# A change to a kernel

A Trainium2 kernel in raw Bass. Each change is traced through the code before it is run; then its result is given, and at the end why.

## The inputs

From the reference program:

~~~python
D_MODEL = 1024
BATCH = 1
SEQ = 256
DEPTH = 1
PLE_DIM = 256
MOBA_HEADS = 8
MOBA_HEAD_DIM = D_MODEL // 16
MOBA_WIDTH = MOBA_HEADS * MOBA_HEAD_DIM
MOBA_BLOCK = 256
MOBA_TOPK = 3
MOBA_Q_CHUNK = 64
RET_HEADS = 4
RET_HEAD_DIM = D_MODEL // 8
RET_WIDTH = RET_HEADS * RET_HEAD_DIM
RET_CHUNK = 256
MIX_WIDTH = MOBA_WIDTH + RET_WIDTH
IN_PROJ_WIDTH = 3 * MOBA_WIDTH + 4 * RET_WIDTH
SEQ_PAD_MULTIPLE = 256
D_FF = 2816
CONV_WIDTH = 3
RMS_EPS = 1e-6
GN_EPS = 1e-5
CHUNK = 64
EPS = 1e-6
ROPE_THETA = 10000.0
A_HEADS = 8
A_DK = 64
A_DV = 64
CONV_K = 4
B_HEADS = 8
B_KV_HEADS = 2
B_HD = 64
IDX_HEADS = 8
IDX_HD = 64
TOPK_MAX = 256
N_GROUPS = 4
EXPERTS_PER_GROUP = 4
N_EXPERTS = N_GROUPS * EXPERTS_PER_GROUP
TOPK_IN_GROUP = 2
D_EXPERT = 256
A_QK_W = A_HEADS * A_DK
A_V_W = A_HEADS * A_DV
B_Q_W = B_HEADS * B_HD
B_KV_W = B_KV_HEADS * B_HD
CONV_W = 2 * A_QK_W + A_V_W
D_IN = sum(n for _, n in IN_SPLITS)
_drawn_inputs = setup_inputs
def setup_inputs(seed=0):
    out = dict(first_inputs(seed))
    for name, value in second_inputs(seed + 1).items():
        if name != "x":
            out[name + "_2"] = value
    return out
def setup_inputs(seed=0):
    import zlib
    import numpy as np
    out = dict(_drawn_inputs(seed))
    spreads = {}
    factors = {'ret_norm': 3.156,
     'conv_b': 2.995,
     'ple_norm': 20.898,
     'b_gate_2': 8.0,
     'a_norm_g_2': 13.444,
     'b_router_group_2': 40.295,
     'b_router_expert_2': 20.314,
     'final_norm_g_2': 8.005,
     'norm2_g_2': 3.646}
    for name, (base, spread) in spreads.items():
        noise = np.random.default_rng([zlib.crc32(name.encode()), seed]).standard_normal(out[name].shape)
        drawn = base * np.exp(spread * noise) if base else spread * noise
        out[name] = jnp.asarray(drawn.astype(out[name].dtype))
    for name, factor in factors.items():
        out[name] = (out[name] * factor).astype(out[name].dtype)
    return out
~~~

## The kernel

This version passes the check below. Parts that the changes do not touch are left out, as marked.

~~~python
from contextlib import ExitStack
import numpy as np
import concourse.bass as bass
from concourse import mybir
from concourse.alu_op_type import AluOpType as ALU
F32 = mybir.dt.float32
F32R = mybir.dt.float32r
I32 = mybir.dt.int32
ACT = mybir.ActivationFunctionType
AX_X = mybir.AxisListType.X
P = 128
S = 256
# ... lines 13 to 30 left out
N_CONSTANT_LOADS = 7
# ... lines 32 to 72 left out
def feature_block(w):
    return [w[:, f * P:(f + 1) * P].reshape(-1, P, P).transpose(1, 0, 2).reshape(P, -1) for f in range(w.shape[1] // P)]
def token_block(w):
    return [w[2 * q * P:(2 * q + 2) * P].reshape(2, P, -1).transpose(1, 0, 2).reshape(P, -1) for q in range(4)]
def row_block(w):
    return [w[q * P:(q + 1) * P] for q in range(w.shape[0] // P)]
# ... lines 79 to 170 left out
CON_KEPT = CON["dist"].start
# ... lines 172 to 233 left out
def program(nc, weights, smalls, x_in, p_in, vec_in, rows, con_in, slot_in, sel_in, pos_in, out):
    ctx = ExitStack()
    with ctx:
        made = {}
        def sem(name):
            if name not in made:
                made[name] = ctx.enter_context(nc.semaphore(name))
            return made[name]
# ... lines 242 to 248 left out
        h_lo = sb("h_lo", KD * S, F32R)
        g_hi = sb("g_hi", KD * S, F32R)
        g_lo = sb("g_lo", KD * S, F32R)
# ... lines 252 to 256 left out
        h_hi, h_lo, g_hi, g_lo = (x[:, :].rearrange("p (k s) -> p k s", s=S) for x in (h_hi, h_lo, g_hi, g_lo))
# ... lines 258 to 265 left out
        con = sb("con", CON_KEPT)
# ... lines 267 to 278 left out
        bank = [ctx.enter_context(nc.psum_tensor(f"bank{i}", [P, 512], F32)) for i in range(8)]
        ident = con[:, CON["ident"]]
# ... lines 281 to 336 left out
        y_hi, y_lo = (x.rearrange("p (t n) -> p t n", t=TILES) for x in (slot_hi, slot_lo))
        slot_hi, slot_lo = (x.rearrange("p (t k c) -> p k t c", t=TILES, c=P) for x in (slot_hi, slot_lo))
        one_hot = rounded("one_hot", work_at, 2 * TILES * D, NT * SLOTS).rearrange("p (t n) -> p t n", t=NT)
        one_hot_t = rounded("one_hot_t", work_at, 2 * TILES * D + NT * SLOTS, TILES * S).rearrange("p (t n) -> p t n", t=TILES)
        slot_silu, slot_act = e_act[:, 0:S], e_act[:, S:2 * S]
        spare = nc.alloc_sbuf_tensor_at("spare", [P, 4 * QUARTER], F32, offset=h_at)
        final_squares = spare[:, 0:NT * D].rearrange("p (t n) -> p t n", t=NT)
        root_row, root_wide = work[:, ARENA - 1280:ARENA - 1024], work[:, ARENA - 1536:ARENA - 1280]
        root_wide = root_wide.rearrange("p (t n) -> p t n", t=NT)
        root_rows = root_row.unsqueeze(1).broadcast_to([P, 2, S])
        def slot_raw(h):
            r = h % SLOT_RING
            if r < RING // 2:
                half = (N_HALVES + r) % (RING // 2)
                return raw[:, 2 * half * QUARTER:2 * (half + 1) * QUARTER]
            if r < RING // 2 + 2:
                return spare[:, (r - RING // 2) * 2 * QUARTER:(r - RING // 2 + 1) * 2 * QUARTER]
            return tok[:, :]
        def slot_quarter(i):
            return slot_raw(i // 2)[:, i % 2 * QUARTER:(i % 2 + 1) * QUARTER]
        tok_hi = [x[:, 4:8, :].rearrange("p k s -> p (k s)") for x in (g_hi, g_lo)]
        tok_lo = [rounded(f"tok_lo{t}", tok_at, t * D, D) for t in range(NT)]
        def slot_column(name):
            return slot_con[:, SLOT_CON[name]]
        place, moved, spot = (slot_route[:, 8 * i:8 * i + 8].rearrange("p (t n) -> p t n", t=NT) for i in range(3))
        slot_number, many = slot_route[:, 24:26], slot_route[:, 26:30]
        many_of = slot_route[:, 84:92].rearrange("p (t n) -> p t n", t=NT)
        overflow = slot_route[:, 30:31]
        overflow_group = slot_route[:, 31:32].bitcast(I32)
        comb_slots = slot_route[:, 32:64].rearrange("p (t e) -> p t e", t=NT)
        slot_weight = slot_route[:, 64:64 + 4 * TILES].rearrange("p (t e) -> p t e", t=TILES)
        e_act = e_act.rearrange("p (b n) -> p b n", b=2)
        (norm_row2,) = carve(ARENA - D, D)
        comb, comb_t = comb.rearrange("p (t e) -> p t e", t=NT), comb_t[0:N_EXPERTS, :]
        small_tok = sb("small_tok", NT * 24)[:, :].rearrange("p (t n) -> p t n", t=NT)
        (beta, beta_root, beta_half, decay_g, index_w, soft_a, soft_b) = (
# ... lines 373 to 378 stand in the diff
        best = sb("best", NT * 8)
        root_bias = sb("root_bias", 2)
        eps = sb("eps", 4)
        def routes(at, n):
            return route[:, at:at + n].rearrange("p (t n) -> p t n", t=NT)
        logits, keys, first, second, masked = (routes(64 * i, NT * n) for i, n in enumerate((20, 16, 16, 16, 16)))
        group_one, group_exp, second_exp = routes(320, 8), routes(328, 8), route[:, 336:338]
        group_max, group_sum, best_key, top, top2, w_first, w_second = (route[:, 340 + 2 * i:342 + 2 * i] for i in range(7))
        def bank_part(i, at, c):
            return bank[i][:, at:at + 4 * c].rearrange("p (m c) -> p m c", c=c)
        def delta_slot(half, run):
            n = 0 if half == DELTA_START - 1 else half - DELTA_START
            if half != DELTA_START and 0 <= n < len(DELTA_SLOTS):
                run(n, *DELTA_SLOTS[n])
        def chunk_rows(c):
            return slice(CHUNK * (c % 2), CHUNK * (c % 2 + 1))
        block = ctx.enter_context(nc.Block())
        def ring(q):
            return slice(q % RING * QUARTER, (q % RING + 1) * QUARTER)
        def pair(u):
            return bank[2 * (u % 2)], bank[2 * (u % 2) + 1]
        @block.sync
        def _(sp):
            for t in range(NT):
                sp.dma_start(x3[:, t, :], x_in[t * P:(t + 1) * P, :]).then_inc(sem("x_loaded"), 16)
            def load_half(half, slot):
                src = weights[bass.ds(half, 1), :, :].rearrange("a p n -> (a p) n")
                sp.dma_start(raw[:, 2 * slot * QUARTER:(2 * slot + 2) * QUARTER], src)\
                    .then_inc(sem(f"half_loaded{slot}"), 16)
            for half in range(3):
                load_half(half, half)
            with sp.Fori(0, N_HALVES // 3 - 1) as i:
                for slot in range(3):
                    sp.wait_ge(sem("lo_done"), i * 6 + 2 * slot + 2)
                    load_half(i * 3 + (3 + slot), slot)
            for half in range(N_HALVES - N_HALVES % 3, N_HALVES):
# ... lines 415 to 457 left out
        def _(act_e):
            for dst, src in ((ident, con_in[:, CON["ident"]]), (vec[:, :], vec_in)):
                act_e.dma_start(dst, src).then_inc(sem("first_constants"), 16)
            def load_constants():
                for dst, src in ((con[:, P:CON_KEPT], con_in[:, P:CON_KEPT]), (con1, con_in[:, CON_KEPT:]),
                                 (small_raw[:, :], smalls), (p_raw, p_in)):
                    act_e.dma_start(dst, src).then_inc(sem("constants_loaded"), 16)
                act_e.dma_start(turns.bitcast(I32), pos_in.partition_broadcast(P)).then_inc(sem("positions_loaded"), 16)
                for name in ("router_b", "a_log", "dt_bias"):
                    act_e.dma_start(row[:, ROW[name]], rows[name].partition_broadcast(P))\
                        .then_inc(sem("constants_loaded"), 16)
# ... lines 469 to 489 left out
            def second_squares():
                nc.scalar.activation(tok3[:, 1, :], x3[:, 1, :], ACT.Square, scale=D ** -0.5, accum_out=stat[:, 1:2])\
                    .then_inc(sem("second_squares"), 1)
                second_squares.count += 1
                act_e.wait_ge(sem("second_squares"), second_squares.count)
                act_e.wait_ge(sem("first_squares"), second_squares.count)
                nc.scalar.activation(stat[:, 2:4], stat[:, 0:2], ACT.Sqrt, bias=eps[:, 0:1]).then_inc(sem("norm_rooted"), 1)
            second_squares.count = 0
# ... lines 498 to 501 left out
                                         scale=v(gain, k)).then_inc(sem("h_hi_done"), 1)
# ... lines 503 to 509 left out
                                         scale=v(gain, k)).then_inc(sem("h_hi_done" if t else "first_h_hi"), 1)
# ... lines 511 to 744 left out
            for q in range(4 * B_IQ, 4 * B_WOUT2):
                tick = q - 4 * B_IQ
                if tick == 2:
                    act_e.wait_ge(sem("constants_loaded"), 16 * N_CONSTANT_LOADS)
# ... lines 749 to 893 left out
        def _(pe):
            mm = nc.tensor.matmul
            def three(dst, w, h, start, stop, weight_stationary):
                passes = ((0, 0), (0, 1), (1, 0)) if weight_stationary else ((0, 0), (1, 0), (0, 1))
                for n, (i, j) in enumerate(passes):
                    a, b = (w[i], h[j]) if weight_stationary else (h[j], w[i])
                    ins = mm(dst, a, b, start=start and n == 0, stop=stop and n == 2, skip_group_check=True)
# ... lines 901 to 910 left out
            def feature_quarter(n, q, dst, h=(h_hi, h_lo), norm=None, middle=None):
# ... lines 912 to 917 left out
                        pe.wait_ge(sem("h_lo_done"), KD * norm + k + 1)
# ... lines 919 to 936 left out
            def token_project(b, u, h=(h_hi, h_lo), beside=lambda f: None, norm=None):
# ... lines 938 to 941 left out
                        pe.wait_ge(sem("h_lo_done"), KD * norm + 2 * f + 2)
                    token_quarter(4 * b + f, u, f, h)
            def token_half(q, u, f, t):
# ... lines 945 to 947 left out
                for j in range(2):
                    k = 2 * f + j
                    ins = three(pair(u)[t][:, :], [x[:, j, :] for x in w],
                                [x[:, k, t * P:(t + 1) * P] for x in (h_hi, h_lo)], k == 0, k == KD - 1, False)
# ... lines 952 to 969 left out
            def spread_root(n, to):
                i = ROOT_ROWS.index(n)
                pe.wait_ge(sem("root_widened"), NT * i + NT)
                for t in range(NT):
                    ins = mm(bank[to][:, t * P:(t + 1) * P], root_wide[:, t, :], ident, start=True, stop=True)
                ins.then_inc(sem("root_spread"), 1)
            def half_quarter(n, q, dst, ks, norm):
                w = [x.rearrange("p (k c) -> p k c", c=P) for x in quarter(q)]
                for k in ks:
                    pe.wait_ge(sem("h_lo_done"), KD * norm + k // 2 * 2 + 2)
                    ins = three(dst, [x[:, k, :] for x in w], [x[:, k, :] for x in (h_hi, h_lo)], k == 0, k == KD - 1, True)
# ... lines 981 to 996 left out
            def scores(n, q3, k3, kf):
                f, at = n % HEADS // 2, HD * (n % 2)
                if n >= 2:
                    pe.wait_ge(sem("negated_ready"), 2 * (n - 1))
                for t in range(NT):
                    ins = mm(bank[4 + n % 2][:, t * P:t * P + (t + 1) * P], q3[at:at + HD, f, t * P:(t + 1) * P],
                             k3[at:at + HD, kf(f), 0:(t + 1) * P], start=True, stop=True)
                ins.then_inc(sem("scores_ready"), 1)
            def turn_p(n):
                p = moba_p[:, n % 2 * 384:(n % 2 + 1) * 384]
                pe.wait_ge(sem("p_ready"), 2 * n + 2)
                if n >= 2:
                    pe.wait_ge(sem("head_stored"), 2 * (n - 1))
                for i in range(3):
                    ins = nc.tensor.transpose(bank[6 + n % 2][:, i * P:(i + 1) * P], p[:, i * P:(i + 1) * P], ident)
                ins.then_inc(sem("p_turned"), 1)
            def head_out(n, v3, at):
                pt = moba_pt[:, n % 2 * 384:(n % 2 + 1) * 384]
                o = bank[6 + n % 2]
                pe.wait_ge(sem("pt_ready"), n + 1)
                mm(o[:, 384:448], pt[:, 0:P], v3[:, 0, at:at + HD], start=True, stop=True)
                mm(o[:, 448:512], pt[:, P:2 * P], v3[:, 0, at:at + HD], start=True, stop=False)
                mm(o[:, 448:512], pt[:, 2 * P:384], v3[:, 1, at:at + HD], start=False, stop=True)\
                    .then_inc(sem("head_out"), 1)
            def ret_scores(h):
                if h == 0:
                    pe.wait_ge(sem("negated_ready"), 2 * HEADS)
                elif h >= 2:
                    pe.wait_ge(sem("ret_s_ready"), 2 * (h - 1))
                s = bank[4 + h % 2]
                mm(s[:, 0:S], rk[:, h, 0:P], rq[:, h, :], start=True, stop=True)
                mm(s[:, S:384], rk[:, h, P:S], rq[:, h, P:S], start=True, stop=True).then_inc(sem("ret_scores"), 1)
            def ret_out(h):
                s = ret_s[:, h % 2 * 384:(h % 2 + 1) * 384]
                o = bank[6 + h // 2][:, h % 2 * S:(h % 2 + 1) * S]
                if h == 0:
                    pe.wait_ge(sem("head_stored"), 2 * HEADS)
                    await_read(5)
                pe.wait_ge(sem("ret_s_ready"), 2 * h + 2)
                e = slice(h * P, (h + 1) * P)
# ... lines 1037 to 1047 stand in the diff
            token_project(B_MV, 2)
            def beside_first(tick):
                if tick == 0:
                    await_read(0)
                    await_read(1)
                if 1 <= tick <= HEADS:
                    turn_p(tick - 1)
                if tick < HEADS:
                    scores(tick, mq, mk, lambda f: f)
                if tick == 2:
                    await_read(2)
                if 2 <= tick < HEADS + 2:
                    head_out(tick - 2, mv, HD * (tick - 2))
                if tick == 10:
                    await_read(3)
                    await_read(4)
                    ret_scores(0)
                if tick == 11:
                    ret_scores(1)
                if tick == 13:
                    ret_out(0)
                    ret_scores(2)
                if tick == 14:
                    ret_out(1)
                    ret_scores(3)
                if tick == 15:
                    ret_out(2)
                    pe.wait_ge(sem("ret_s_ready"), 2 * RET_HEADS)
                    mix_turn(0)
            def mix_turn(k0):
                for k in range(k0, k0 + 4):
                    for t in range(NT):
                        ins = nc.tensor.transpose(bank[4 + k // 2][:, k % 2 * S + t * P:k % 2 * S + (t + 1) * P],
                                                  tok3[:, t, k * P:(k + 1) * P], ident)
                    if k % 2:
                        ins.then_inc(sem("mix_turned"), 1)
            feature_project(B_RQ, 3, lambda f: beside_first(f))
            feature_project(B_RK, 4, lambda f: beside_first(4 + f))
            token_project(B_RV, 5, beside=lambda f: beside_first(8 + f))
            token_project(B_RG, 6, beside=lambda f: beside_first(12 + f))
            ret_out(3)
            for n, (c, f) in enumerate(WOUT_ORDER):
# ... lines 1090 to 1095 stand in the diff
                token_quarter(4 * B_WOUT + n, 7 + c, f, (g_hi, g_lo))
                if n == 6:
                    await_read(7)
                    turn_half(1, 0)
            def first_quarter(q0, norm, dst):
                await_quarter(q0)
                half_quarter(q0, q0, dst, range(4), norm)
                await_read(8)
                turn_half(norm, 1)
                half_quarter(q0, q0, dst, range(4, KD), norm).then_inc(sem("quarter_done"), 1)
            def up_block(base, q0, i, free, norm=None):
                pe.wait_ge(sem(f"pair_free{1 - i}"), free)
                if norm is not None:
                    first_quarter(base + q0, norm, pair(1 - i)[0][:, 0:S])
                for f in range(0 if norm is None else 1, 4):
                    if norm is not None and f == 3:
                        spread_root(norm, 4)
                    feature_quarter(base + q0 + f, q0 + f, pair(1 - i)[f // 2][:, f % 2 * S:(f % 2 + 1) * S])
            def down_block(base, q0, n_up, start, stop, count=4):
                for k in range(count):
                    if k % 2 == 0:
                        pe.wait_ge(sem("act_lo_done"), n_up + k // 2 + 1)
                    row_quarter(base + q0 + k, q0 + k, bank[4:8], (g_hi, g_lo), k, start and k == 0,
                                stop and k == count - 1)
            def ffn_step(base, n, start):
                up_block(base, 0, 0, n + 8, 1 if start else None)
                up_block(base, 4, 1, n + 10)
                if start:
                    pe.wait_ge(sem("root_row_ready"), 2)
                down_block(base, 8, n, start, False)
            ffn_step(4 * B_FFN, 0, True)
            with pe.Fori(1, FFN_STEPS) as i:
                ffn_step(i * 12 + 4 * B_FFN, i * 2, False)
            n = 2 * FFN_STEPS
            up_block(4 * B_FFN_LAST, 0, 0, n + 8)
            pe.wait_ge(sem("pair_free0"), n + 10)
            pe.wait_ge(sem("p_split"), 2)
            q = 4 * B_PLE_DOWN
            for k in range(2):
                await_quarter(q + k)
                for t in range(NT):
                    if k == 0 and t == 1:
                        pe.wait_ge(sem("pair_free1"), n + 10)
                    for c in range(2):
                        ins = three(bank[2 * t + c][:, :], [x[:, c * 512:(c + 1) * 512] for x in quarter(q + k)],
                                    [x[:, k, t * P:(t + 1) * P] for x in (p_hi, p_lo)], k == 0, k == 1, False)
                ins.then_inc(sem("quarter_done"), 1)
            pe.wait_ge(sem("act_lo_done"), n + 1)
            for c in range(2):
                for k in range(2):
                    await_quarter(q + 2 + k)
                    for t in range(NT):
                        ins = three(bank[4 + 2 * t + c][:, :], [x[:, c * 512:(c + 1) * 512] for x in quarter(q + 2 + k)],
                                    [x[:, k, t * P:(t + 1) * P] for x in (g_hi, g_lo)], False, k == 1, False)
                    if c:
                        ins.then_inc(sem("quarter_done"), 1)
                        if k == 0:
                            pe.wait_ge(sem("x_summed"), NT)
                            turn_half(2, 0)
                if c == 0:
                    ins.then_inc(sem("down_half_done"), 1)
            def turn_last(f):
                if f == 1:
                    pe.wait_ge(sem("x_summed"), 2 * NT)
                    turn_half(2, 1)
            token_project(B_PLE_GATE, 22, norm=2, beside=turn_last)
            await_pair(23)
            for t in range(NT):
                for f in range(4):
# ... lines 1165 to 1170 stand in the diff
                pe.wait_ge(sem("first_h_lo"), KD * TILE_NORMS.index(3) + 2 * f + 2)
                token_half(4 * B_AZ + f, 24, f, 0)
            norm_turn_tile(3, 1)
            for f in range(4):
                pe.wait_ge(sem("h_lo_done"), KD * 3 + 2 * f + 2)
                token_half(4 * B_AZ + f, 24, f, 1)
            pe.wait_ge(sem("constants_loaded"), 16 * N_CONSTANT_LOADS)
            def small_project(norm, at, n, done, small_rows):
                for k in range(KD):
                    pe.wait_ge(sem("h_lo_done"), KD * norm + max(k + 1, 2))
                    c = slice(at + k * n, at + (k + 1) * n)
                    ins = three(bank[4][0:n, 0:S], (sm_hi[:, c], sm_lo[:, c]), [x[:, k, :] for x in (h_hi, h_lo)],
                                k == 0, k == KD - 1, True)
                ins.then_inc(sem("small_rows_ready"), 1)
                pe.wait_ge(sem("small_rows_stored"), 1 + (norm == 4))
                for t in range(NT):
                    ins = nc.tensor.transpose(bank[4][:, t * n:(t + 1) * n], small_rows[0:n, t * P:(t + 1) * P],
                                              ident[0:n, 0:n])
                ins.then_inc(sem(done), 1)
            small_project(3, 0, 24, "small_ready", small_rows)
            def rotate(r):
                src = (iq[:, 0:2, :], iq[:, 2:4, :], ik[:, 0:1, :], bk[:, :, :], bq[:, 0:2, :], bq[:, 2:4, :])[r]
                pe.wait_ge(sem("unturned_stored"), 2 * (r // 2) + 2)
                if r == 0:
                    pe.wait_ge(sem("small_stored"), 1)
                if r >= 2:
                    pe.wait_ge(sem("rope_added"), 2 * (r - 2) + 2)
                n = S if r == 2 else 512
                mm(bank[6 + r % 2][:, 0:n], con[:, CON["rotate"]], src, start=True, stop=True)\
                    .then_inc(sem("rotated"), 1)
            def index_scores(x):
                t, keys = (0, P) if x == 0 else (1, S)
                heads = range(8) if x == 0 else range(4 * (x - 1), 4 * x)
                if x == 0:
                    pe.wait_ge(sem("rope_added"), 6)
                for odd in (0, 1):
                    if x:
                        pe.wait_ge(sem("index_added"), ((0, 0), (4, 8), (10, 12))[x][odd])
                    for j, h in enumerate(heads[odd::2]):
                        at = HD * odd
                        ins = mm(bank[4 + odd][:, j * keys:(j + 1) * keys], iq[at:at + HD, h // 2, t * P:(t + 1) * P],
                                 ik[at:at + HD, 0, 0:keys], start=True, stop=True)
                    ins.then_inc(sem("index_scores"), 1)
            def kv_project(b, u):
# ... lines 1215 to 1222 left out
                for t in range(NT):
                    for k in range(KD):
                        ins = three(pair(u)[1][:, S + t * P:S + (t + 1) * P], [x[:, k, :] for x in w],
                                    [x[:, k, t * P:(t + 1) * P] for x in (h_hi, h_lo)], k == 0, k == KD - 1, False)
# ... lines 1227 to 1266 left out
            def decay_sums():
                pe.wait_ge(sem("small_made"), 3)
                for t in range(NT):
                    g, at = decay_g[:, t, :], 24 * t
                    mm(bank[5][:, at:at + 8], con[:, CON["tri"]], g, start=True, stop=True)
                    mm(bank[5][:, at + 8:at + 16], con[:, CON["upper"]], g, start=True, stop=True)
                    for c in range(2):
                        for odd in range(2):
                            ins = mm(bank[5][HD * odd:HD * (odd + 1), at + 16 + 4 * c:at + 20 + 4 * c],
                                     con[:, CON["chunk_ones"]][:, c * CHUNK:(c + 1) * CHUNK], g[:, odd::2],
                                     start=True, stop=True)
                ins.then_inc(sem("small_ready"), 1)
            def square_sums():
                pe.wait_ge(sem("negated_ready"), 4 * HEADS)
                pe.wait_ge(sem("squared"), 4)
                for t in range(NT):
                    for f in range(8):
                        at = f % 2 * S + t * P
                        ins = mm(bank[4][:, t * 16 + 2 * f:t * 16 + 2 * f + 2], squares[:, f // 2, at:at + P],
                                 con[:, CON["head_sum"]][:, 0:P:HD], start=True, stop=True)
                ins.then_inc(sem("square_sums"), 1)
            def spread_roots(i):
# ... lines 1289 to 1291 left out
                for f in range(2):
                    for t in range(NT):
                        of = roots_wide[i // 2][:, t, (4 * (i % 2) + 2 * f) * HD:(4 * (i % 2) + 2 * f + 2) * HD]
                        ins = mm(bank[4 + i % 2][:, f * S + t * P:f * S + (t + 1) * P], of, ident, start=True, stop=True)
# ... lines 1296 to 1300 left out
            def delta_decay(n, t):
# ... lines 1302 to 1304 left out
                for b, mask, x in ((6, "tri", g_upper[t]), (7, "upper", g_tri[t])):
                    for g in range(2):
                        ins = mm(bank[b][:, S * g:S * g + S], con[:, CON[mask]], x[:, g::2, :], start=True, stop=True)
# ... lines 1308 to 1316 left out
            def delta_stage(n, stage, t, g):
# ... lines 1318 to 1322 left out
                def each(b, column, lhs, rhs):
                    w = rhs.shape[2]
                    for m in range(4):
                        for c in range(2):
                            rows = chunk_rows(c)
                            ins = mm(bank[b][rows, column + m * w:column + (m + 1) * w], lhs[rows, m, :], rhs[rows, m, :],
# ... lines 1329 to 1331 left out
                if stage == "scores":
                    for column, other in ((0, ak), (S, aq)):
                        for m in range(4):
                            for c in range(2):
                                chunk = slice(t * P + c * CHUNK, t * P + (c + 1) * CHUNK)
                                ins = mm(bank[second][chunk_rows(c), column + m * CHUNK:column + (m + 1) * CHUNK],
# ... lines 1338 to 1349 left out
                elif stage == "far":
                    m_, m_t = (bank_part(first, 0, P)[:, :, i * CHUNK:(i + 1) * CHUNK] for i in range(2))
                    for dst, lhs, rhs in ((m_, inverse_t, d["far"]), (m_t, d["far"], inverse_t)):
                        for m in range(4):
                            for c in range(2):
                                rows = chunk_rows(c)
                                mm(dst[rows, m, :], lhs[rows, m, :], rhs[rows, m, :], start=True, stop=True)
# ... lines 1357 to 1361 left out
                else:
                    for c in range(2):
# ... lines 1364 to 1367 left out
                        for m in range(4):
                            ins = mm(bank_part(first, 0, P)[at:at + HD, m, rows], d["pair"][rows, m, HD:P],
# ... lines 1370 to 1373 left out
            def old_state(n, c):
                t, rows = c // 2, chunk_rows(c)
                delta_await(n, (0, 1))
                for column, lhs, l0 in ((0, w_t[t], rows.start), (S, aq, t * P + rows.start)):
                    for m in range(4):
                        for g in range(2):
                            own = slice(HD * g, HD * g + HD)
                            ins = mm(bank[4 + 2 * g][rows, column + m * HD:column + (m + 1) * HD],
# ... lines 1382 to 1384 left out
            def new_values(n, c):
# ... lines 1386 to 1388 left out
                    return v_new[rows, g, m * HD:(m + 1) * HD] if c else delta[0][g]["u"][rows, m, :]
                for m in range(4):
                    for g in range(2):
                        mm(bank[5 + 2 * g][HD * g:HD * g + HD, S + m * HD:S + (m + 1) * HD], k_dec[t][rows, 2 * m + g, :],
                           value(g, m), start=True, stop=True)
                for g in range(2):
                    for m in range(4):
                        ins = mm(bank[5 + 2 * g][rows, m * HD:(m + 1) * HD], delta[t][g]["qk_t"][rows, m, :], value(g, m),
                                 start=True, stop=True)
                    ins.then_inc(sem(f"delta_ready{g}"), 1)
            def delta_step(n, kind, of):
                if kind == "decay":
                    delta_decay(n, of)
                elif kind == "begin":
                    delta_begin(n, of)
                elif kind == "old":
                    old_state(n, of)
                elif kind == "new":
                    new_values(n, of)
                else:
                    for g in range(2):
                        delta_stage(n, kind, of, g)
            def beside(block_):
                first = 4 * (block_ - B_IQ)
                return {"beside": lambda f: second_beside(first + f)}
            def with_middle(block_):
                first = 4 * (block_ - B_IQ)
                return beside(block_) | {"middle": lambda f: second_middle(first + f)}
            feature_project(B_IQ, 25)
            kv_project(B_KV, 26)
            feature_project(B_BQ, 27, **with_middle(B_BQ))
            for i in range(3):
                feature_project(B_AQ + i, 28 + i, **with_middle(B_AQ + i))
            for i in range(4):
                feature_project(B_GATES + i, 31 + i, **with_middle(B_GATES + i))
            for i in range(2):
                for f in range(4):
# ... lines 1426 to 1433 stand in the diff
                    if f == 0:
                        pe.wait_ge(sem("mix_lo_done"), 12 + 4 * i)
                    await_quarter(q)
                    w = [x.rearrange("p (f k c) -> p f k c", f=2, c=P) for x in quarter(q)]
                    for j in range(2):
                        if j:
                            delta_slot(2 * (q - 4 * B_IQ) + 1, delta_step)
                        for k in range(4):
                            ins = three(pair(u)[f % 2][:, j * S:(j + 1) * S], [x[:, j, k, :] for x in w],
                                        [x[:, 4 * (1 - i) + k, :] for x in (g_hi, g_lo)], k == 0, k == 3, True)
                    ins.then_inc(sem("quarter_done"), 1)
            for n, (c, f) in enumerate(WOUT2_ORDER):
                if f == 0:
                    await_pair(39 + c)
                pe.wait_ge(sem("merged_lo_done"), f + 1)
                token_quarter(4 * B_WOUT2 + n, 39 + c, f, (h_hi, h_lo))
                if n == 6:
                    await_read(39)
                    turn_half(4, 0)
            def first_expert():
                q, logits = 4 * B_MOE, bank[4][0:20, 0:S]
                def router(ks):
                    for k in ks:
                        pe.wait_ge(sem("h_lo_done"), KD * 4 + k // 2 * 2 + 2)
                        at = slice(KD * 24 + 20 * k, KD * 24 + 20 * (k + 1))
                        ins = three(logits, (sm_hi[:, at], sm_lo[:, at]), [x[:, k, :] for x in (h_hi, h_lo)],
                                    k == 0, k == KD - 1, True)
                    return ins
                def gate(f, ks):
                    await_quarter(q + f)
                    return half_quarter(q + f, q + f, pair(1)[0][:, f * S:(f + 1) * S], ks, 4)
                gate(0, range(4))
                await_read(40)
                turn_half(4, 1)
                router(range(KD)).then_inc(sem("small_rows_ready"), 1)
                gate(0, range(4, KD)).then_inc(sem("quarter_done"), 1)
# ... lines 1470 to 1485 left out
            def count_tokens():
# ... lines 1487 to 1489 left out
                mm(bank[5][:, 0:4], before, group_one[:, 0, :], start=True, stop=True)
                mm(bank[5][:, 4:8], ones, group_one[:, 0, :], start=True, stop=False)
                mm(bank[5][:, 4:8], before, group_one[:, 1, :], start=False, stop=True)
                for t in range(NT):
                    ins = mm(bank[5][:, 8:12], ones, group_one[:, t, :], start=t == 0, stop=t == 1)
                ins.then_inc(sem("route_products"), 1)
            def gather(dst, k, of):
                for t in range(NT):
                    for x in (tok_hi, tok_lo):
                        ins = mm(dst, x[t][:, k * P:(k + 1) * P], one_hot[:, t, of], start=t == 0 and x is tok_hi,
                                 stop=t == 1 and x is tok_lo, skip_group_check=True)
# ... lines 1501 to 1520 left out
            for e in range(DENSE):
                ins = mm(bank[2][:, e * S:(e + 1) * S], selectors[0:N_EXPERTS, e * P:(e + 1) * P], comb_t, start=True, stop=True)
# ... lines 1523 to 1525 left out
            for j in range(TILES):
                for t in range(NT):
                    ins = mm(bank[3][:, S + 16 * j:S + 16 * (j + 1)], one_hot[:, t, j * P:(j + 1) * P].bitcast(F32),
# ... lines 1529 to 1537 left out
            for k in range(4):
# ... lines 1539 to 1541 left out
                row_quarter(q, q, bank[4:8], (g_hi, g_lo), k, k == 0, k == 3)
# ... lines 1543 to 1570 left out
            def slot_down(i, s, q):
# ... lines 1572 to 1580 left out
                for c in range(2):
                    ins = three(y_banks(tile)[c][:, :], [x[:, c * 512:(c + 1) * 512] for x in w],
                                [x[:, q - 4, 0:P] for x in (g_hi, g_lo)], first, q == 5 and last_of_tile(s), False)
                ins.then_inc(sem("quarter_done"), 1)
            total = {(0, 0): bank[0], (0, 1): bank[6], (1, 0): bank[7], (1, 1): bank[1]}
            def scatter(t, c, tiles):
                for tile in tiles:
                    for y in (y_hi, y_lo):
                        ins = mm(total[t, c][:, :], one_hot_t[:, tile, t * P:(t + 1) * P], y[:, tile, c * 512:(c + 1) * 512],
                                 start=tile == 0 and y is y_hi, stop=tile == TILES - 1 and y is y_lo, skip_group_check=True)
# ... lines 1591 to 1608 left out
            for c in range(2):
                for k in range(2):
                    ins = three(y_banks(GROUPS)[c][:, :], [x[:, c * 512:(c + 1) * 512] for x in quarter(N_QUARTERS + last + k)],
                                [x[:, k, 0:P] for x in (g_hi, g_lo)], False, k == 1, False)
# ... lines 1613 to 1621 left out
        def _(dve):
# ... lines 1623 to 1628 left out
            def rsqrt(y, root, v_, done=None, count=1):
# ... lines 1630 to 1633 left out
                if done:
                    ins.then_inc(sem(done), 1)
                    dve.wait_ge(sem(done), count)
# ... lines 1637 to 1643 left out
            def norm(n=None):
                V.tensor_tensor_reduce(tok3[:, 0, :], x3[:, 0, :], x3[:, 0, :], 1.0 / D, 0.0, ALU.mult, ALU.add,
                                       stat[:, 0:1]).then_inc(sem("first_squares"), 1)
                norm.count += 1
                for squares in ("first_squares", "second_squares"):
                    dve.wait_ge(sem(squares), norm.count)
                link(V.tensor_scalar(stat[:, 6:8], stat[:, 0:2], RMS_EPS, None, ALU.add))
                dve.wait_ge(sem("norm_rooted"), norm.count)
# ... lines 1652 to 1656 left out
            norm.count = 0
# ... lines 1658 to 1665 left out
            def norm_lo(n, gain, ks=range(KD)):
                for k in ks:
                    dve.wait_ge(sem("h_hi_done"), KD * n + k // 2 * 2 + 2)
                    V.scalar_tensor_tensor(h_lo[:, k, :], bank[turned_bank(n, k)][:, k % 2 * S:(k % 2 + 1) * S], v(gain, k),
                                           h_hi[:, k, :].bitcast(F32), ALU.mult, ALU.subtract)\
                        .then_inc(sem("h_lo_done"), 1)
# ... lines 1672 to 1675 left out
                                    ALU.mult).then_inc(sem(f"pair_free{u % 2}"), 1)
            def store_tokens(b, u, dst):
                for t in range(NT):
                    dve.wait_ge(sem("quarter_done"), 4 * b + 4)
                    V.tensor_scalar(dst[:, t, :], pair(u)[t][:, :], stat[:, 4 + t:5 + t], None, ALU.mult)\
                        .then_inc(sem(f"pair_free{u % 2}"), 1)
            def norm_lo_tile(n, gain, t, ks):
                of = slice(t * P, (t + 1) * P)
                for k in ks:
                    if t:
                        dve.wait_ge(sem("h_hi_done"), KD * n + k // 4 * 4 + 4)
                    else:
                        dve.wait_ge(sem("first_h_hi"), KD * TILE_NORMS.index(n) + k // 4 * 4 + 4)
                    V.scalar_tensor_tensor(h_lo[:, k, of], tile_bank(t, k), v(gain, k), h_hi[:, k, of].bitcast(F32),
                                           ALU.mult, ALU.subtract).then_inc(sem("h_lo_done" if t else "first_h_lo"), 1)
            def negate(n, mask):
                dve.wait_ge(sem("scores_ready"), n + 1)
                if n >= 2:
                    dve.wait_ge(sem("p_turned"), n - 1)
                p = moba_p[:, n % 2 * 384:(n % 2 + 1) * 384]
                for t, part in ((0, slice(0, P)), (1, slice(P, 384))):
                    i = 2 * (n % HEADS) + t
                    V.tensor_tensor_reduce(p[:, part], bank[4 + n % 2][:, part], mask(t), -HD ** -0.5, 3e38,
                                           ALU.add, ALU.min, stat[:, 32 + i:33 + i]).then_inc(sem("negated_ready"), 1)
            def store_head(n, at):
                dve.wait_ge(sem("head_out"), n + 1)
                i = 2 * (n % HEADS)
                link(V.reciprocal(stat[:, 48 + i:50 + i], stat[:, 48 + i:50 + i]))
                for t in range(NT):
                    V.tensor_scalar(tok3[:, t, at:at + HD], bank[6 + n % 2][:, 384 + HD * t:448 + HD * t],
                                    stat[:, 48 + i + t:49 + i + t], None, ALU.mult).then_inc(sem("head_stored"), 1)
            def ret_decay(h):
                dve.wait_ge(sem("ret_scores"), h + 1)
                if h >= 2:
                    dve.wait_ge(sem("ret_out"), h - 1)
                s, d = ret_s[:, h % 2 * 384:(h % 2 + 1) * 384], decay[:, h * S:(h + 1) * S]
# ... lines 1712 to 1717 stand in the diff
            norm()
            widen_root()
            V.tensor_scalar(stat[:, 24:26], stat[:, 4:6], 0.5, None, ALU.mult).then_inc(sem("roots_halved"), 1)
            dve.wait_ge(sem("first_constants"), 32)
            norm_lo(0, "attn_norm")
            store_root_row(0, 2)
            dve.wait_ge(sem("constants_loaded"), 16 * N_CONSTANT_LOADS)
            for h in range(HEADS):
                V.tensor_scalar(bias[:, h, :], dist, -(HD ** 0.5) * 2.0 ** (-8.0 * (h + 1) / HEADS), None,
                                ALU.mult).then_inc(sem("bias_ready"), 1)
            store_scaled(B_MQ, 0, mq)
            store_scaled(B_MK, 1, mk)
            for hi_, lo_, src in ((p_hi, p_lo, p_raw.rearrange("p (k s) -> p k s", s=S)),
                                  (sm_hi[:, :], sm_lo[:, :], small_raw[:, :])):
                link(V.tensor_copy(hi_, src))
                V.tensor_tensor(lo_, src, hi_.bitcast(F32), ALU.subtract).then_inc(sem("p_split"), 1)
            dve.wait_ge(sem("positions_loaded"), 16)
            link(V.tensor_copy(angle, turns.bitcast(I32)))
            link(V.tensor_scalar(angle, angle, v("inv_freq"), None, ALU.mult))
            for dst, shift in ((sin, 0.0), (cos, 0.25)):
                link(V.tensor_scalar(dst, angle, 1 / (2 * np.pi), shift, ALU.mult, ALU.add))
                link(V.tensor_scalar(dst, dst, ROUND, -ROUND, ALU.add, ALU.add))
            for dst, whole, shift in ((turns, sin, 0.0), (angle, cos, np.pi / 2)):
                link(V.scalar_tensor_tensor(dst, whole, -TWO_PI[0], angle, ALU.mult, ALU.add))
                link(V.scalar_tensor_tensor(dst, whole, -TWO_PI[1], dst, ALU.mult, ALU.add))
                link(V.scalar_tensor_tensor(dst, whole, -TWO_PI[2], dst, ALU.mult, ALU.add))
                if shift:
                    link(V.tensor_scalar(dst, dst, shift, None, ALU.add))
                V.tensor_scalar(dst, dst, 3.1415925, -3.1415925, ALU.min, ALU.max).then_inc(sem("angles_ready"), 1)
            V.tensor_scalar(gate_bias[:, :], v("b_gate", 0, 2 * KD), 0.5, None, ALU.mult).then_inc(sem("constants_made"), 1)
            V.memset(root_bias[:, 0:1], HD * 4 * RMS_EPS)
            V.memset(root_bias[:, 1:2], 4 * RMS_EPS).then_inc(sem("constants_made"), 1)
            dve.wait_ge(sem("bias_ready"), HEADS)
            for tick in range(16):
                if tick == 2:
                    store_tokens(B_MV, 2, mv)
# ... lines 1754 to 1767 left out
            def mix_lo(k, n, gain=None):
                dve.wait_ge(sem("mix_hi_done"), n // 2 * 2 + 2)
                src, hi_ = bank[4 + k // 2][:, (k % 2) * S:(k % 2 + 1) * S], g_hi[:, k, :].bitcast(F32)
                if gain is None:
                    ins = V.tensor_tensor(g_lo[:, k, :], src, hi_, ALU.subtract)
                else:
                    ins = V.scalar_tensor_tensor(g_lo[:, k, :], src, gain, hi_, ALU.mult, ALU.subtract)
# ... lines 1775 to 1826 left out
            def ffn_up(b, i, n_up, f):
# ... lines 1828 to 1849 left out
                V.tensor_tensor(g_lo[:, 2 * i:2 * i + 2, :], act[:, i, :].rearrange("p (f s) -> p f s", s=S),
# ... lines 1851 to 1911 left out
            def spread(column, n):
                return column.unsqueeze(2).broadcast_to([column.shape[0], column.shape[1], n])
            def each_of(a, n):
                return a.unsqueeze(1).broadcast_to([a.shape[0], n, a.shape[1]])
# ... lines 1916 to 1932 left out
            def rope(r):
                x = (iq[:, 0:2, :], iq[:, 2:4, :], ik[:, 0:1, :], bk[:, :, :], bq[:, 0:2, :], bq[:, 2:4, :])[r]
                n = x.shape[1]
# ... lines 1936 to 1983 left out
            def choose_keys():
# ... lines 1985 to 1993 left out
                def limit(t, acc, eight):
                    part = acc[:, t * P:(t + 1) * P]
                    return V.tensor_tensor(part, part if t else index[:, 0, 0:P], con[:, CON["key_limit"]], ALU.add)
# ... lines 1997 to 2004 left out
            def delta_masks(t):
                dve.wait_ge(sem("small_made"), 3)
                for dst, mask in ((g_upper[t], "upper_c"), (g_tri[t], "tri_c")):
                    V.tensor_tensor(dst, each_of(con[:, CON[mask]], HEADS), spread(decay_g[:, t, :], CHUNK), ALU.mult)\
# ... lines 2009 to 2049 left out
            def second_decay(n, t):
                for b in (6, 7):
                    for g in range(2):
                        dve.wait_ge(sem(f"delta_scalar{g}"), delta_count(DELTA_SCALAR, DELTA_SLOTS[:n + 1]) + b - 7)
                    for g in range(2):
                        d, done, of = delta[t][g], sem(f"delta_vector{g}"), bank_part(b, S * g, CHUNK)
                        for name, mask in ((("far", "far_c"), ("near", "near_c")), (("qk_t", "tri_c"), ("near_t", "near_tc")))[b - 6]:
                            V.tensor_tensor(d[name], of, each_of(con[:, CON[mask]], 4), ALU.mult).then_inc(done, 1)
            def delta_decay(n, t):
                if t:
                    return second_decay(n, t)
                for g in range(2):
                    d, done = delta[t][g], sem(f"delta_vector{g}")
                    dve.wait_ge(sem(f"delta_scalar{g}"), delta_count(DELTA_SCALAR, DELTA_SLOTS[:n + 1]))
                    V.tensor_tensor(d["far"], d["near"], each_of(con[:, CON["far_c"]], 4), ALU.mult).then_inc(done, 1)
                    V.tensor_tensor(d["qk_t"], d["near_t"], each_of(con[:, CON["tri_c"]], 4), ALU.mult).then_inc(done, 1)
                    V.tensor_tensor(d["near"], d["near"], each_of(con[:, CON["near_c"]], 4), ALU.mult).then_inc(done, 1)
                    V.tensor_tensor(d["near_t"], d["near_t"], each_of(con[:, CON["near_tc"]], 4), ALU.mult)\
# ... lines 2068 to 2081 left out
            def delta_stage(n, stage, t, g):
# ... lines 2083 to 2093 left out
                elif stage == "square":
                    made(V.tensor_copy(fourth_t, low))
                    made(V.tensor_tensor(inverse_t, each_of(con[:, CON["ident_c"]], 4), d["near_t"], ALU.subtract))
# ... lines 2097 to 2101 left out
                elif stage == "far":
                    m_, m_t = (bank_part(4 + 2 * g, 0, P)[:, :, i * CHUNK:(i + 1) * CHUNK] for i in range(2))
                    made(V.tensor_copy(d["m_both"][:, :, 0:CHUNK], m_))
                    made(V.tensor_tensor(d["m_both"][:, :, CHUNK:P], each_of(con[:, CON["ident_c"]], 4), m_t, ALU.subtract))
                elif stage in ("second", "third"):
                    made(V.tensor_tensor(d["square" if stage == "second" else "far"], each_of(con[:, CON["ident_c"]], 4), low,
# ... lines 2108 to 2204 left out
            def merged_low(f):
                dve.wait_ge(sem("merged_hi_done"), f + 1)
                V.scalar_tensor_tensor(h_lo[:, 2 * f:2 * f + 2, :], gates[:, 2 * f:2 * f + 2, :], 0.5,
# ... lines 2208 to 2225 left out
            dve.wait_ge(sem("h_lo_done"), 5 * KD)
# ... lines 2227 to 2237 left out
            prior = con[:, CON["prior"]]
            link(V.tensor_reduce(group_max, glog, AX_X, ALU.max))
            def first_best(one, x, largest):
                n = x.shape[2]
# ... lines 2242 to 2328 left out
            for i in range(DENSE):
                dve.wait_ge(sem("expert_hi_done"), i + 1)
                V.tensor_tensor(g_lo[:, 2 * i:2 * i + 2, :], e_act[:, i, :].rearrange("p (f s) -> p f s", s=S),
# ... lines 2332 to 2354 left out
            def slot_act_low(s):
                dve.wait_ge(sem("slot_act_copied"), 2 * s + 1)
                V.tensor_tensor(g_lo[:, 0, 0:P], bank[2][:, 0:P], g_hi[:, 0, 0:P].bitcast(F32), ALU.subtract)\
# ... lines 2358 to 2362 left out
                V.tensor_tensor(g_lo[:, 1, 0:P], bank[3][:, 0:P], g_hi[:, 1, 0:P].bitcast(F32), ALU.subtract)\
# ... lines 2364 to 2412 left out
def kernel(**a):
# ... lines 2414 to 2436 left out
    ap = {name: nc.dram_tensor(f"{name}_dram", v.shape, mybir.dt.from_np(v.dtype), kind="ExternalInput").ap()
# ... lines 2438 to 2444 left out
~~~

## The check

Each version is built for the chip and then run in the instruction-level simulator with its race detector on. The run must end, and the outputs must be finite and agree with the reference within bounds. A version can fail by a data race, a semaphore race, a deadlock, NaN or inf, wrong values, a read of memory that it has not written, or a refusal by the build. The simulator fills memory that was never written with NaN and refuses most reads of bytes that still belong to an earlier tile.

## Change 1, to the kernel above

~~~diff
--- before.py
+++ after.py
@@ -373,6 +373,7 @@
             sb(n, NT * HEADS)[:, :].rearrange("p (t h) -> p t h", t=NT)
             for n in ("beta", "beta_root", "beta_half", "decay_g", "index_w", "soft_a", "soft_b"))
         small_rows = tok[:, 0:S]
+        warm = h_lo[:, 4:6, :].rearrange("p f s -> p (f s)")
         rate = sb("rate", HEADS)
         gate_bias = sb("gate_bias", 2 * KD)
         exp_g = sb("exp_g", NT * 24)[:, :].rearrange("p (t n) -> p t n", t=NT)
@@ -1037,11 +1038,18 @@
                 mm(o[:, 0:P], s[:, 0:P], rv[:, 0, e], start=True, stop=True)
                 mm(o[:, P:S], s[:, P:S], rv[:, 0, e], start=True, stop=False)
                 mm(o[:, P:S], s[:, S:384], rv[:, 1, e], start=False, stop=True).then_inc(sem("ret_out"), 1)
+            def keep_warm(to, count):
+                for i in range(count):
+                    mm(bank[to][:, :], warm[:, 0:P], warm, start=True, stop=True, skip_group_check=True)
+            pe.wait_ge(sem("warm_ready"), 1)
+            keep_warm(3, 11)
             pe.wait_ge(sem("first_constants"), 32)
             pe.wait_ge(sem("x_loaded"), 16 * NT)
             turn_half(0, 0)
             turn_half(0, 1)
+            keep_warm(3, 4)
             spread_root(0, 2)
+            keep_warm(3, 6)
             feature_project(B_MQ, 0, norm=0)
             pe.wait_ge(sem("root_row_ready"), 1)
             feature_project(B_MK, 1)
@@ -1090,6 +1098,7 @@
                 if f == 0:
                     await_pair(7 + c)
                 if n == 3:
+                    keep_warm(5, 6)
                     pe.wait_ge(sem("ret_gated"), NT)
                     mix_turn(4)
                 pe.wait_ge(sem("mix_lo_done"), 2 * f + 2)
@@ -1165,6 +1174,7 @@
                     ins = token_half(4 * (B_PLE_GATE + 1) + f, 23, f, t)
                 if t == 0:
                     ins.then_inc(sem("tile_ready"), 1)
+            keep_warm(7, 8)
             norm_turn_tile(3, 0)
             await_pair(24)
             for f in range(4):
@@ -1426,8 +1436,10 @@
                     q = 4 * (B_PROJ + i) + f
                     second_beside(q - 4 * B_IQ)
                     if i == 1 and f == 0:
+                        keep_warm(4, 4)
                         pe.wait_ge(sem("o_gated"), NT)
                         mix_turn(0)
+                        keep_warm(7, 6)
                     u = 35 + 2 * i + f // 2
                     if f % 2 == 0:
                         await_pair(u)
@@ -1712,6 +1724,7 @@
                 V.tensor_tensor(s[:, 0:S], bank[4 + h % 2][:, 0:S], d, ALU.mult).then_inc(sem("ret_s_ready"), 1)
                 V.tensor_tensor(s[:, S:384], bank[4 + h % 2][:, S:384], d[:, 0:P], ALU.mult)\
                     .then_inc(sem("ret_s_ready"), 1)
+            V.memset(warm.bitcast(F32), 1.0).then_inc(sem("warm_ready"), 1)
             V.memset(eps[:, 0:1], RMS_EPS)
             V.memset(eps[:, 1:2], GN_EPS).then_inc(sem("constants_made"), 1)
             dve.wait_ge(sem("x_loaded"), 16 * NT)
~~~

### Trace

1. The hunks in order.
 - `warm` is a new view of `h_lo[:, 4:6, :]`: 2 x 256 = 512 F32R columns. No new space is taken.
 - `keep_warm(to, count)` adds matmuls with `warm[:, 0:P]` stationary and `warm` moving, writing all 512 columns of `bank[to]`, with no increment. The PE stream gains a wait on `warm_ready`, then `keep_warm(3, 11)`, then 4 and 6 more around `spread_root(0, 2)`.
 - WOUT loop, `n == 3`: `keep_warm(5, 6)` before the `ret_gated` wait.
 - After the second PLE gate: `keep_warm(7, 8)`.
 - Projection loop, `i == 1 and f == 0`: `keep_warm(4, 4)` before the `o_gated` wait, and `keep_warm(7, 6)` after `mix_turn(0)`.
 - DVE: `V.memset(warm.bitcast(F32), 1.0)` increments `warm_ready` by 1.

2. Operands. Stationary is [128, 128], moving is [128, 512], and the output is [128, 512] fp32, which is 2 KiB and exactly one bank. That is within the Trainium skill's PSUM rule of one bank per matmul. The contraction is over 128 partitions on both sides. `h_lo` is F32R, the type the other matmuls already take from it. The memset writes 1.0, which is exact in any rounding of fp32. Whether the builder objects to an F32R operand written through an F32 view is not decided by any printed line. Legal as far as the lines reach.

3. First use of `warm`. DVE issues the memset before its `x_loaded` wait and increments `warm_ready` to 1. PE executes `pe.wait_ge(sem("warm_ready"), 1)` before the first of the 11 matmuls. The write therefore precedes the reads, under the same bytes, and the semaphore has one increment and one wait. Neither an unwritten read nor a semaphore race arises here.

4. Who next writes `h_lo[:, 4:6, :]`? After `norm()`, `widen_root()` and the `first_constants` wait, DVE runs `norm_lo(0, "attn_norm")`. For each k it waits `dve.wait_ge(sem("h_hi_done"), KD * n + k // 2 * 2 + 2)` and then writes `h_lo[:, k, :]`. For n = 0:
 - k = 0, 1 wait for 2 and k = 2, 3 wait for 4; these write outside `warm`.
 - k = 4, 5 wait for 6 and write exactly the two planes of `warm`.
 - k = 6, 7 wait for 8 and write outside it.

5. Are the 11 first matmuls ordered before those writes? They stand before `turn_half(0, 0)` and `turn_half(0, 1)` on PE. `norm_lo` reads `bank[turned_bank(n, k)]`, the turned values, and `h_hi_done` comes from ScalarE, which makes `h_hi` from the turned halves. The Trainium skill says matmuls start and complete in program order. A completion increment on a later transpose therefore covers the 11. The increments inside `turn_half` are left out, but the data path needs them. These 11 close.

6. Are the 4 matmuls after `turn_half(0, 1)` ordered before the k = 4 write? PE order is: turn, turn, 4 reads of `warm`, the wait on `root_widened`, two matmuls into bank 2 with `root_spread` + 1, 6 reads of `warm`, then `feature_project(B_MQ, 0, norm=0)`. The transposes release ScalarE, ScalarE raises `h_hi_done` to 6, and DVE may then write `h_lo[:, 4, :]`. That chain leaves PE at the transposes, before the 4 reads. `keep_warm` has no `then_inc`. Only `root_spread` comes after the 4 reads, and the printed `norm_lo` does not wait for it.

7. Could an unseen wait on `root_spread` save the case? It would cover the 4 at most. The 6 reads in the second `keep_warm(3, 6)` come after the `root_spread` increment. The next thing PE does is the projection with `norm=0`. Its printed line `pe.wait_ge(sem("h_lo_done"), KD * norm + k + 1)` waits for 1, 2, ... 8, with `h_lo_done` incremented by `norm_lo`. The quarter increment that would prove the 6 reads finished comes from a project that itself needs `h_lo_done` to reach 8, so including k = 4 and 5. If DVE waited for that increment before writing k = 4, the kernel would hang, and the passing kernel had no reason for any such wait. Hence no semaphore path leads from the 6 reads to the two DVE writes.

8. Is there order the other way, from the writes to the reads? Before the 6 reads PE waits on `warm_ready`, `first_constants`, `x_loaded` and `root_widened`; the DVE work behind these, `widen_root()` included, runs before `norm_lo(0, ...)`. The first `h_lo_done` wait comes after the 6. The reads of `warm` and the DVE writes to `h_lo[:, 4, :]` and `h_lo[:, 5, :]` are therefore unordered both ways. The Trainium skill calls the engines independent and unsynchronised access to one memory a hazard. The garbage result in bank 3 is harmless to the numbers, yet the accesses conflict in SBUF: a write-after-read race.

9. Does bank 3 itself cause trouble early? `feature_project(B_MQ, 0)` uses `pair(0)`, banks 0 and 1; `spread_root(0, 2)` uses bank 2. Bank 3 belongs to `pair(1)`, first written for B_MK later on PE with start, in PE order. The value of `turned_bank(0, k)` is left out.

10. `keep_warm(5, 6)` at `n == 3`. Bank 5 held mix planes k = 2, 3 from `mix_turn(0)`, read by `mix_lo`. A prior wait `mix_lo_done` of 2f + 2 with f = 1 gives 4 and would free it. `WOUT_ORDER` is left out, so whether f = 1 has occurred by n = 2 is not shown. The `warm` reads here precede `turn_half(1, 0)` on PE, so the norm 1 writes to `h_lo` come after them.

11. `keep_warm(7, 8)`. Bank 7 was an accumulator of the down projection, and the wait on `x_summed` at 2 * NT has passed. The `norm=2` project waited for `h_lo_done` to cover its planes. The next `h_lo` writes follow `norm_turn_tile(3, 0)`, later on PE. No conflict shows.

12. `keep_warm(4, 4)` and `keep_warm(7, 6)`. The first stands before the `o_gated` wait, while bank 4 has been a delta bank, written by `old_state` at `bank[4 + 2 * g]`. The lines in which DVE or ScalarE read that bank last are left out, so a second conflict is possible but open. `keep_warm(7, 6)` stands after that wait. `merged_low(2)` rewrites `warm` later, after projection results that PE makes afterwards.

13. Ranking. The unordered pair of steps 6 to 8 occurs at the very start, on every schedule, since it rests on missing semaphores rather than timing. The bank 4 question is later and only possible. No wait was added that could hang, and the numbers would probably survive. The forecast is that the race detector reports PE reads of `h_lo[:, 4:6, :]` against the `norm_lo(0)` writes.

Verdict before the run: it fails with a data race (chance of passing: 7 in 100).

### Result

The version failed with a data race.

~~~text
RaceCondition: Single-core race (core 0)
WRITE(h_lo) without proper synchronization with prior op READ(h_lo) which is PE instruction #39, but this WRITE is only synchronized with PE instructions through #23.
Prior Instruction I-2032 :  PE Matmult out=[dt.float32@bank3_set:[[512, 128], [1, 512]]] in=[dt.float32r@h_lo_set+1024:[[2048, 128], [1, 512]], dt.float32r@h_lo_set+1024:[[2048, 128], [1, 128]]] start_tensor_calc=True stop_tensor_calc=True tile_size=(128, 128) tile_position=(0, 0) 
Current Instruction I-7607 : DVE TensorScalarPtr wait:S[h_hi_done]>=6 out=[dt.float32r@h_lo_set+1024:[[2048, 128], [1, 256]]] in=[dt.float32@bank6_set:[[512, 128], [1, 256]], dt.float32@vec_set+4:[[198, 128], [1, 1]], dt.float32@h_hi_set+1024:[[2048, 128], [1, 256]]] op0=AluOpType.mult reverse0=False op1=AluOpType.subtract reverse1=False apply_transpose=False is_tensor_scalar_addr=False is_scalar_tensor_tensor=True is_tensor_tensor_scan=False negate_second_output=False  update:S[h_lo_done]++1
  Fil
~~~

## Trying a fix

Steps 6 to 8 found this fault: the DVE write at `h_lo` offset 1024, waiting for `h_hi_done` >= 6, knows PE only through #23, while the reported read is PE #39. The repair must order planes 4 and 5 after all 21 early `keep_warm` reads, so the last `keep_warm(3, 6)` matmul needs an increment for DVE.

~~~diff
--- before.py
+++ after.py
@@ -1041,5 +1041,6 @@
             def keep_warm(to, count):
                 for i in range(count):
-                    mm(bank[to][:, :], warm[:, 0:P], warm, start=True, stop=True, skip_group_check=True)
+                    ins = mm(bank[to][:, :], warm[:, 0:P], warm, start=True, stop=True, skip_group_check=True)
+                return ins
             pe.wait_ge(sem("warm_ready"), 1)
             keep_warm(3, 11)
@@ -1050,5 +1051,5 @@
             keep_warm(3, 4)
             spread_root(0, 2)
-            keep_warm(3, 6)
+            keep_warm(3, 6).then_inc(sem("warm_read"), 1)
             feature_project(B_MQ, 0, norm=0)
             pe.wait_ge(sem("root_row_ready"), 1)
@@ -1733,5 +1734,7 @@
             V.tensor_scalar(stat[:, 24:26], stat[:, 4:6], 0.5, None, ALU.mult).then_inc(sem("roots_halved"), 1)
             dve.wait_ge(sem("first_constants"), 32)
-            norm_lo(0, "attn_norm")
+            norm_lo(0, "attn_norm", range(4))
+            dve.wait_ge(sem("warm_read"), 1)
+            norm_lo(0, "attn_norm", range(4, KD))
             store_root_row(0, 2)
             dve.wait_ge(sem("constants_loaded"), 16 * N_CONSTANT_LOADS)
~~~

PE finishes matmuls in order, so one increment covers all 21 reads. Before it PE needs `root_widened`, raised ahead of `norm_lo` on DVE, and no `h_lo_done`, so the new wait should not deadlock. The order and counts of `h_lo_done` stay as they were. Later groups read `warm` before the PE work that leads to its next rewrite. The main remaining risk is `keep_warm(4, 4)`, which overwrites delta bank 4 before the `o_gated` wait, and whose last reader is left out. Chance of passing: 66 in 100.

The patched version passed the check.

The run confirms that the new wait ends the race and deadlocks nothing; the patched version was not run on a chip. It also passes with the 512-column `keep_warm(4, 4)`, the risk that the forecast named. The patch cures the fault and keeps every warm-up call. It gives up the overlap of the last filler matmuls with the `norm_lo` writes from k = 4 on. Another place to mend is `warm` itself, given bytes of its own, if SBUF has the space.

## Why change 1 failed

The deciding rule comes from the code and the message: a semaphore orders a write only after the PE work that precedes the increment it waits on.

Before the change these lines were protected because no PE instruction read planes 4 and 5 of `h_lo` before `norm_lo` had written them, and the first printed PE wait of that projection is on `h_lo_done`.

On a chip the late reads would only change sums in bank 3, which the code next overwrites with `start` for B_MK; `h_lo` itself gets right values. So the checker objects, as far as the code shows; not run.

The trace in hindsight. The forecast was right. Steps 6 to 8 decided it, and step 4 had the wait that the message shows. The result settles the doubt in step 7 about an unseen wait, since the write is ordered behind none of the ten late reads. Steps 9, 10 and 12 touch left-out lines (`turned_bank`, `WOUT_ORDER`, the last readers of bank 4). The possible bank 4 fault of step 12 did not show: the patched version keeps that call over 512 columns and passes.

To carry over. When filler matmuls borrow a live buffer, find the next writer of those bytes and check that some wait ahead of the write, direct or through a chain of other waits, can pass only after the last filler read has completed. Fillers that come after the write need the opposite order: a wait for the write ahead of the first of them.
